# Retiming of the attention start-up and closing sequences, with score tiles packed into fewer PSUM banks and one query tile moved to another SBUF pool

A Trainium2 kernel in Tile, reviewed for correctness before it was run.

## The reference

~~~python
import math
import jax, jax.numpy as jnp
from jax import lax
import numpy as np
D_MODEL = 1024
BATCH = 1
SEQ = 512
DEPTH = 2
CONV_A_WIDTH = 512
CONV_A_KERNEL = 31
CONV_B_WIDTH = 512
CONV_B_KERNEL = 3
N_HEADS = 8
HEAD_DIM = 64
V_HEAD_DIM = 2 * HEAD_DIM
ATTN_QK_WIDTH = N_HEADS * 2 * HEAD_DIM
ATTN_V_WIDTH = N_HEADS * V_HEAD_DIM
Q_BLOCK = 128
ROPE_THETA = 10000.0
N_BRANCHES = 3
D_FF = 4 * D_MODEL
N_ADA = 6
NORM_EPS = 1e-6
IN_SIZES = (2 * CONV_A_WIDTH,
            3 * CONV_B_WIDTH,
            ATTN_QK_WIDTH,
            ATTN_QK_WIDTH,
            ATTN_V_WIDTH,
            N_BRANCHES * D_MODEL)
D_IN_PROJ = sum(IN_SIZES)
IN_SPLITS = tuple(int(s) for s in np.cumsum(IN_SIZES)[:-1])
kernel_name = "hybrid_conv_shortconv_diffattn_block"
def rmsnorm(x, g):
    xf = x.astype(jnp.float32)
    y = xf * lax.rsqrt(jnp.mean(xf * xf, axis=-1, keepdims=True) + NORM_EPS)
    return (y * g.astype(jnp.float32)).astype(x.dtype)
def layernorm(x, g, b):
    xf = x.astype(jnp.float32)
    mu = jnp.mean(xf, axis=-1, keepdims=True)
    var = jnp.mean(jnp.square(xf - mu), axis=-1, keepdims=True)
    y = (xf - mu) * lax.rsqrt(var + NORM_EPS)
    return (y * g.astype(jnp.float32) + b.astype(jnp.float32)).astype(x.dtype)
def modulate(h, shift, scale):
    return h * (1.0 + scale[:, None, :]) + shift[:, None, :]
def causal_depthwise_conv(x, w):
    k = w.shape[0]
    return lax.conv_general_dilated(
        x, w[:, None, :].astype(x.dtype), window_strides=(1,), padding=[(k - 1, 0)],
        dimension_numbers=('NWC', 'WIO', 'NWC'), feature_group_count=x.shape[-1])
def rope_tables(positions, dtype):
    inv_freq = ROPE_THETA ** (-jnp.arange(0, HEAD_DIM, 2, dtype=jnp.float32) / HEAD_DIM)
    ang = positions.astype(jnp.float32)[..., None] * inv_freq
    cos = jnp.cos(ang)[:, :, None, None, :].astype(dtype)
    sin = jnp.sin(ang)[:, :, None, None, :].astype(dtype)
    return cos, sin
def apply_rope(t, cos, sin):
    t1, t2 = jnp.split(t, 2, axis=-1)
    return jnp.concatenate([t1 * cos - t2 * sin, t2 * cos + t1 * sin], axis=-1)
def diff_attention(q, k, v, lam, subln_g, lambda_init):
    bsz, seq = q.shape[0], q.shape[1]
    scale = HEAD_DIM ** -0.5
    outs = []
    for i in range(seq // Q_BLOCK):
        lo, hi = i * Q_BLOCK, (i + 1) * Q_BLOCK
        qb, kb, vb = q[:, lo:hi], k[:, :hi], v[:, :hi]
        s = jnp.einsum('bqhcd,bkhcd->bhcqk', qb, kb).astype(jnp.float32) * scale
        mask = (lo + jnp.arange(Q_BLOCK))[:, None] >= jnp.arange(hi)[None, :]
        p = jax.nn.softmax(jnp.where(mask, s, -jnp.inf), axis=-1)
        a = p[:, :, 0] - lam * p[:, :, 1]
        outs.append(jnp.einsum('bhqk,bkhd->bqhd', a.astype(vb.dtype), vb))
    o = jnp.concatenate(outs, axis=1)
    o = rmsnorm(o, subln_g) * (1.0 - lambda_init)
    return o.reshape(bsz, seq, N_HEADS * V_HEAD_DIM)
def setup_inputs(seed: int = 0) -> dict:
    key = jax.random.key(seed)
    ks = iter(jax.random.split(key, 32))
    f32 = jnp.float32
    def nrm(shape, scale):
        return jax.random.normal(next(ks), shape, f32) * scale
    def gain(shape):
        return 1.0 + nrm(shape, 0.02)
    L, D = DEPTH, D_MODEL
    x = jax.random.normal(next(ks), (BATCH, SEQ, D), f32)
    c = jax.random.normal(next(ks), (BATCH, D), f32)
    offset = jax.random.randint(next(ks), (BATCH, 1), 0, SEQ, dtype=jnp.int32)
    positions = (offset + jnp.arange(SEQ, dtype=jnp.int32)[None, :]).astype(jnp.int32)
    return {
        "x": x,
        "c": c,
        "positions": positions,
        "w_ada": nrm((L, D, N_ADA * D), 0.5 * D ** -0.5),
        "b_ada": nrm((L, N_ADA * D), 0.02),
        "norm_mix_g": gain((L, D)),
        "w_in": nrm((L, D, D_IN_PROJ), D ** -0.5),
        "conv_a_w": nrm((L, CONV_A_KERNEL, CONV_A_WIDTH), CONV_A_KERNEL ** -0.5),
        "conv_a_b": nrm((L, CONV_A_WIDTH), 0.02),
        "ln_a_g": gain((L, CONV_A_WIDTH)),
        "ln_a_b": nrm((L, CONV_A_WIDTH), 0.02),
        "w_a_out": nrm((L, CONV_A_WIDTH, D), CONV_A_WIDTH ** -0.5),
        "conv_b_w": nrm((L, CONV_B_KERNEL, CONV_B_WIDTH), CONV_B_KERNEL ** -0.5),
        "w_b_out": nrm((L, CONV_B_WIDTH, D), CONV_B_WIDTH ** -0.5),
        "lam_q1": nrm((L, HEAD_DIM), 0.1),
        "lam_k1": nrm((L, HEAD_DIM), 0.1),
        "lam_q2": nrm((L, HEAD_DIM), 0.1),
        "lam_k2": nrm((L, HEAD_DIM), 0.1),
        "subln_g": gain((L, V_HEAD_DIM)),
        "w_c_out": nrm((L, ATTN_V_WIDTH, D), ATTN_V_WIDTH ** -0.5),
        "w_out": nrm((L, D, D), D ** -0.5),
        "norm_mlp_g": gain((L, D)),
        "w_ff1": nrm((L, D, D_FF), D ** -0.5),
        "w_ff2": nrm((L, D_FF, D), D_FF ** -0.5),
        "final_g": gain((D,)),
    }
def reference(x, c, positions, w_ada, b_ada, norm_mix_g, w_in, conv_a_w, conv_a_b,
              ln_a_g, ln_a_b, w_a_out, conv_b_w, w_b_out, lam_q1, lam_k1, lam_q2,
              lam_k2, subln_g, w_c_out, w_out, norm_mlp_g, w_ff1, w_ff2, final_g):
    bsz, seq, _ = x.shape
    cos, sin = rope_tables(positions, x.dtype)
    c_act = jax.nn.silu(c)
    for l in range(DEPTH):
        lambda_init = 0.8 - 0.6 * math.exp(-0.3 * l)
        ada = jnp.einsum('bd,de->be', c_act, w_ada[l]) + b_ada[l]
        sh_m, sc_m, g_m, sh_f, sc_f, g_f = jnp.split(ada, N_ADA, axis=-1)
        h = modulate(rmsnorm(x, norm_mix_g[l]), sh_m, sc_m)
        proj = jnp.einsum('bsd,de->bse', h, w_in[l])
        a_in, b_in, q, k, v, gate_pre = jnp.split(proj, IN_SPLITS, axis=-1)
        a = jax.nn.glu(a_in, axis=-1)
        a = causal_depthwise_conv(a, conv_a_w[l]) + conv_a_b[l]
        a = jax.nn.silu(layernorm(a, ln_a_g[l], ln_a_b[l]))
        y_a = jnp.einsum('bsc,cd->bsd', a, w_a_out[l])
        bg, cg, xb = jnp.split(b_in, 3, axis=-1)
        y_b = jnp.einsum('bsc,cd->bsd', bg * causal_depthwise_conv(cg * xb, conv_b_w[l]), w_b_out[l])
        q = apply_rope(q.reshape(bsz, seq, N_HEADS, 2, HEAD_DIM), cos, sin)
        k = apply_rope(k.reshape(bsz, seq, N_HEADS, 2, HEAD_DIM), cos, sin)
        v = v.reshape(bsz, seq, N_HEADS, V_HEAD_DIM)
        lam = (jnp.exp(jnp.sum(lam_q1[l].astype(jnp.float32) * lam_k1[l].astype(jnp.float32)))
               - jnp.exp(jnp.sum(lam_q2[l].astype(jnp.float32) * lam_k2[l].astype(jnp.float32)))
               + lambda_init)
        o = diff_attention(q, k, v, lam, subln_g[l], lambda_init)
        y_c = jnp.einsum('bsc,cd->bsd', o, w_c_out[l])
        g_a, g_b, g_c = jnp.split(jax.nn.sigmoid(gate_pre), N_BRANCHES, axis=-1)
        merged = g_a * y_a + g_b * y_b + g_c * y_c
        x = x + g_m[:, None, :] * jnp.einsum('bsd,de->bse', merged, w_out[l])
        h = modulate(rmsnorm(x, norm_mlp_g[l]), sh_f, sc_f)
        f = jnp.square(jax.nn.relu(jnp.einsum('bsd,df->bsf', h, w_ff1[l])))
        x = x + g_f[:, None, :] * jnp.einsum('bsf,fd->bsd', f, w_ff2[l])
    return rmsnorm(x, final_g)
_drawn_inputs = setup_inputs
def setup_inputs(seed=0):
    import zlib
    import numpy as np
    out = dict(_drawn_inputs(seed))
    spreads = {}
    factors = {'norm_mix_g': 4.813,
     'conv_a_b': 64.0,
     'ln_a_g': 200.0,
     'ln_a_b': 200.0,
     'lam_q1': 3.419,
     'lam_k1': 12.233,
     'lam_q2': 3.21,
     'lam_k2': 4.491,
     'subln_g': 200.0,
     'norm_mlp_g': 21.234,
     'final_g': 25.121}
    for name, (base, spread) in spreads.items():
        noise = np.random.default_rng([zlib.crc32(name.encode()), seed]).standard_normal(out[name].shape)
        drawn = base * np.exp(spread * noise) if base else spread * noise
        out[name] = __import__('jax').numpy.asarray(drawn.astype(out[name].dtype))
    for name, factor in factors.items():
        out[name] = (out[name] * factor).astype(out[name].dtype)
    return out
~~~

## The kernel before

This version passed the check below.

Parts that the change does not touch are left out, as marked.

~~~python
import heapq
import math
from contextlib import ExitStack
import concourse.bass as bass
import concourse.tile as tile
from concourse import mybir
from concourse.masks import make_identity
from concourse._compat import with_exitstack
F32 = mybir.dt.float32
F32R = mybir.dt.float32r
I32 = mybir.dt.int32
AF = mybir.ActivationFunctionType
ALU = mybir.AluOpType
AX = mybir.AxisListType
P = 128
D = 1024
S = 512
L = 2
KD = D // P
NTB = S // P
NH = 8
DFF = 4096
CA_K = 31
CB_K = 3
EPS = 1e-6
NEG = -1.0e30
NF = 3
STEP = 4096
WDELAY = 1
LAM = 2
ON_DVE = ((2, 3), (1, 5), (8, 3), (3, 7))
START = (
    "i0 a0 y1 x1 a1 a2 y0 i1 y2 a3 v0 a4 x2 v7 y3 a5 v5 e0 y4 y7 y6 y5 v3 n h2 d0 r0 h0 l2 z "
    "h3 a6 l0 s0 c0 h1 l3 l1 x6 b t0 q0 m0 e1 d1 h4 x4 h7 l4 h6 e2 r1 l6 p2 p3 s1 a7 c1 p0 t1 "
    "p1 q1 r2 h5 d2 h8 m1 h9 s2 c2 l5 p6 h12 p5 h11 l8 l7 t2 e3 p4 d3 p7 h13 q2 m2 r3 l11 l9 "
    "l12 h10 l10 h14 s3 c3 p8 h15 t3 i2 l14 p11 p9 l15 q3 m3 p10 p12 l13 h16 p13 l16 p14 p15"
)
QSTEP, COMB, AWAIT, PWAIT, PERIOD = 2, 2, 3, 4, 9
CPACE, ADA0, ADA1, APACE = 0.71, 2.36, 2.19, 1.62
ADA_BR = 0
FIRST = 2
RWAIT = 2
RDELAY = (0, 1, 1)
CLOSE_MLP = (
    "P1a0 P0a0 P0a1 R0a P2a0 P2a1 R2a P1a1 S2a R1a S1a S0a P0b0 P0b1 C0a X0 V0a R0b P1b0 B0a "
    "P1b1 U3a U0a P2b0 U2a R1b L0a L3a U1a P2b1 U5a L2a L1a X1 F0a0 F1a0 R2b S0b U4a S1b U7a "
    "S2b C0b U6a L5a L4a V0b L6a F2a0 B0b L7a U1b U0b U3b U2b F1a1 L0b L1b L3b U6b F0a1 L2b "
    "U4b F2a1 U5b F0b0 U7b L4b F1b0 L5b L6b L7b F0b1 F2b0 F1b1 X2 F2b1"
)
CLOSE_MIX = (
    "P1a0 P0a0 P0a1 R0a P2a0 P2a1 R2a P1a1 S2a R1a S1a S0a P0b0 P0b1 C0a X0 V0a R0b P1b0 B0a "
    "P1b1 U3a U0a P2b0 U2a R1b L0a L3a U1a P2b1 U5a L2a L1a X1 F0a0 F1a0 R2b S0b U4a S1b U7a "
    "S2b C0b U6a L5a L4a V0b L6a F2a0 B0b L7a U1b U0b U3b U2b F1a1 L0b L1b L3b U6b F0a1 L2b "
    "U4b F2a1 U5b F0b0 U7b L4b F1b0 L5b L6b L7b F0b1 F2b0 F1b1 X2 F2b1"
)
C_BADA, C_NMIX, C_NMLP, C_CAB, C_LNG, C_LNB, C_CBW, C_SUB, C_FG = 0, 48, 56, 64, 68, 72, 76, 88, 89
NROW = 97
SH_M, SC_M, G_M, SH_F, SC_F, G_F = range(6)
@with_exitstack
def kernel_body(
    ctx: ExitStack,
    tc: tile.TileContext,
    x, c, positions, w_ada, b_ada, norm_mix_g, w_in, conv_a_w, conv_a_b,
    ln_a_g, ln_a_b, w_a_out, conv_b_w, w_b_out, lam_q1, lam_k1, lam_q2,
    lam_k2, subln_g, w_c_out, w_out, norm_mlp_g, w_ff1, w_ff2, final_g,
    rope_c, out,
):
    nc = tc.nc
    V, A, T, G = nc.vector, nc.scalar, nc.tensor, nc.gpsimd
    PS = bass.MemoryType.PSUM
    const = ctx.enter_context(tc.tile_pool(name="const", bufs=1))
    xpool = ctx.enter_context(tc.tile_pool(name="xpool", bufs=1))
    slots = ctx.enter_context(tc.tile_pool(name="slots", bufs=1))
    wraw = ctx.enter_context(tc.tile_pool(name="wraw", bufs=2))
    wpool = ctx.enter_context(tc.tile_pool(name="wpool", bufs=3))
    adap = ctx.enter_context(tc.tile_pool(name="adap", bufs=3))
    small = ctx.enter_context(tc.tile_pool(name="small", bufs=4))
    psum = ctx.enter_context(tc.tile_pool(name="psum", bufs=1, space=PS))
    cnt = [0]
    def nm(s):
        cnt[0] += 1
        return f"{s}{cnt[0]}"
    SLOTS = dict(h=16, qk=16, o=8, v=8, at=5, cv=8, f=7)
    def slot(tag, dt=F32, shape=None):
        return slots.tile(shape or [P, S], dt, tag=tag, name=nm(tag), bufs=SLOTS[tag])
    def ftile(dt=F32, shape=None):
        return slot("f", dt, shape)
    def ps_mm():
        return psum.tile([P, S], F32, tag="mm", name=nm("mm"), bufs=3)
    def ps_s():
        return psum.tile([P, S], F32, tag="s", name=nm("s"), bufs=2)
    def ps_t():
        return psum.tile([P, S], F32, tag="t", name=nm("t"), bufs=3)
    def stile(n, dt=F32):
        return small.tile([P, n], dt, tag="st", name=nm("st"), bufs=24)
    tasks = []
    clock = [0, 0, 0]
    def spawn(g, delay=0):
        heapq.heappush(tasks, (clock[0] + delay, clock[1], g))
        clock[1] += 1
    def run_due():
        while tasks and tasks[0][0] <= clock[0]:
            g = heapq.heappop(tasks)[2]
            try:
                d = next(g)
            except StopIteration:
                continue
            spawn(g, max(1, d))
    def step():
        clock[0] += 1
        run_due()
    def mm(ps, lhsT, rhs, start, stop, n):
        T.matmul(ps, lhsT, rhs, start=start, stop=stop)
        clock[2] += n
        if clock[2] >= STEP:
            clock[2] -= STEP
            step()
    def pacer(p):
        left = 0.0
        while True:
            left += p()
            n = int(left)
            left -= n
            yield n
    ident = const.tile([P, P], F32, name="ident")
    make_identity(nc, ident)
    inv1024 = const.tile([P, 1], F32, name="inv1024")
    V.memset(inv1024, 1.0 / D)
    inv512 = const.tile([P, 1], F32, name="inv512")
    V.memset(inv512, 1.0 / 512)
    ones1 = const.tile([P, 1], F32, name="ones1")
    V.memset(ones1, 1.0)
    nhalf = const.tile([P, 4], F32, name="nhalf")
    V.memset(nhalf, -0.5)
    mask = const.tile([P, S], F32, name="mask")
    G.memset(mask, 0.0)
    G.affine_select(
        out=mask[:, 384:512], in_=mask[:, 384:512], pattern=[[-1, 128]],
        compare_op=ALU.is_ge, fill=NEG, base=0, channel_multiplier=1,
    )
    prm, caw = {}, {}
    written = set()
    def params(l, eng=None):
        prm[l] = const.tile([P, NROW], F32, name=f"prm{l}")
        groups = (
            (
                (C_BADA, 48, b_ada[l].rearrange("(a p) -> a p", p=P)),
                (C_NMIX, 8, norm_mix_g[l].rearrange("(a p) -> a p", p=P)),
            ),
            (
                (C_NMLP, 8, norm_mlp_g[l].rearrange("(a p) -> a p", p=P)),
                (C_CAB, 4, conv_a_b[l].rearrange("(a p) -> a p", p=P)),
                (C_LNG, 4, ln_a_g[l].rearrange("(a p) -> a p", p=P)),
                (C_LNB, 4, ln_a_b[l].rearrange("(a p) -> a p", p=P)),
                (C_CBW, 12, conv_b_w[l].rearrange("k (a p) -> (k a) p", p=P)),
                (C_SUB, 1, subln_g[l].rearrange("(a p) -> a p", p=P)),
                (C_FG, 8, final_g.rearrange("(a p) -> a p", p=P)),
            ),
        )
        for gi, grp in enumerate(groups):
            c0, n = grp[0][0], sum(g[1] for g in grp)
            prow = ftile(F32, [n, P])
            for r0, m_, src in grp:
                G.dma_start(prow[r0 - c0 : r0 - c0 + m_, :], src)
            yield 15
            pt = ps_t()
            T.transpose(pt[:, :n], prow, ident[:n, :n])
            yield 1
            V.tensor_copy(prm[l][:, c0 : c0 + n], pt[:, :n])
            written.add((l, gi))
            yield 1
        V.tensor_scalar(out=subg[:, l : l + 1], in0=prm[l][:, C_SUB : C_SUB + 1],
                        scalar1=1.0 - lam_init[l], scalar2=None, op0=ALU.mult)
        written.add((l, "sub"))
    def taps(l):
        crow = ftile(F32, [CA_K * 4, P])
        G.dma_start(crow, conv_a_w[l].rearrange("k (a p) -> (k a) p", p=P))
        yield 4
        pt = ps_t()
        T.transpose(pt[:, : CA_K * 4], crow, ident[: CA_K * 4, : CA_K * 4])
        yield 5
        caw[l] = const.tile([P, CA_K * 4], F32, name=f"caw{l}")
        V.tensor_scalar(out=caw[l], in0=pt[:, : CA_K * 4], scalar1=0.5, scalar2=None, op0=ALU.mult)
    lam_init = [0.8 - 0.6 * math.exp(-0.3 * l) for l in range(L)]
    nlam = const.tile([P, 2], F32, name="nlam")
    subg = const.tile([P, 2], F32, name="subg")
    def lambdas():
        lq, lk = slot("at", F32, [1, L, 2, 64]), slot("at", F32, [1, L, 2, 64])
        for j, (a, b) in enumerate(((lam_q1, lam_k1), (lam_q2, lam_k2))):
            G.dma_start(lq[:, :, j, :], a[None, :, :])
            G.dma_start(lk[:, :, j, :], b[None, :, :])
        yield 15
        V.tensor_tensor(lq, lq, lk, op=ALU.mult)
        ls, le, ll = stile(4), stile(4), stile(2)
        V.tensor_reduce(out=ls[0:1, :], in_=lq.rearrange("p l j d -> p (l j) d"), op=ALU.add, axis=AX.X)
        ones = ftile(F32, [1, P])
        V.memset(ones, 1.0)
        yield 1
        A.activation(le[0:1, :], ls[0:1, :], AF.Exp)
        yield 1
        for l in range(L):
            V.scalar_tensor_tensor(
                out=ll[0:1, l : l + 1], in0=le[0:1, 2 * l + 1 : 2 * l + 2], scalar=-lam_init[l],
                in1=le[0:1, 2 * l : 2 * l + 1], op0=ALU.add, op1=ALU.subtract)
        yield 2
        pt = ps_t()
        T.matmul(pt[:, 0:2], ones, ll[0:1, :], start=True, stop=True)
        yield 1
        V.tensor_copy(nlam, pt[:, 0:2])
        written.add("lam")
    ada = [const.tile([P, 48], F32, name=f"ada{l}") for l in range(L)]
    gsc = [const.tile([P, 16], F32, name=f"gsc{l}") for l in range(L)]
    cact = const.tile([P, 8], F32, name="cact")
    ada_known = [set() for _ in range(L)]
    def ada_done(l, q, n, sm):
        v = q // 8
        dst = ada[l][:, q : q + n]
        ada_known[l].update(range(q, q + n))
        assert (l, 1 if v == SC_F else 0) in written and (l, 0) in written
        V.tensor_tensor(dst, sm, prm[l][:, C_BADA + q : C_BADA + q + n], op=ALU.add)
        if v in (SC_M, SC_F):
            f = (0 if v == SC_M else 8) + q % 8
            g0 = (C_NMIX if v == SC_M else C_NMLP) + q % 8
            V.scalar_tensor_tensor(out=gsc[l][:, f : f + n], in0=dst, scalar=1.0,
                                   in1=prm[l][:, g0 : g0 + n], op0=ALU.add, op1=ALU.mult)
        if v == G_M:
            V.tensor_scalar(out=dst, in0=dst, scalar1=0.5, scalar2=None, op0=ALU.mult)
    def ada_product(part, r, k):
        if k == 0:
            V.tensor_scalar(out=part, in0=r, scalar1=cact[:, 0:1], scalar2=None, op0=ALU.mult)
        else:
            V.scalar_tensor_tensor(out=part, in0=r, scalar=cact[:, k : k + 1], in1=part,
                                   op0=ALU.mult, op1=ALU.add)
    def ada_task(vs, pace):
        todo = [(l, v, half, k) for l, v in vs for half in range(2) for k in range(8)]
        raw, fetched = [], [0]
        def fetch():
            if fetched[0] == len(todo):
                return
            l, v, half, k = todo[fetched[0]]
            fetched[0] += 1
            r = adap.tile([P, 512], F32, tag="araw", name=nm("araw"))
            nc.sync.dma_start(r, w_ada[l, k * P : k * P + P, v * D + half * 512 : v * D + half * 512 + 512])
            raw.append(r)
        def total(part, l, q):
            yield 1
            pt = ps_t()
            for j in range(4):
                T.transpose(pt[:, j * P : (j + 1) * P], part[:, j * P : (j + 1) * P], ident)
            fetch()
            yield 1
            sm = stile(4)
            V.tensor_reduce(out=sm, in_=pt.rearrange("p (a b) -> p a b", a=4), op=ALU.add, axis=AX.X)
            ada_done(l, q, 4, sm)
        for _ in range(3):
            fetch()
        yield 6
        pc = pacer(pace)
        for l, v, half, k in todo:
            while hold[0] or not raw:
                yield 1
            r = raw.pop(0)
            if k == 0:
                part = r
            ada_product(part, r, k)
            if k:
                fetch()
            if k == 7:
                spawn(total(part, l, v * 8 + half * 4))
            n = next(pc)
            if n:
                yield n
    def wspecs(l):
        s = []
        wi = w_in[l]
        for hp in range(NH // 2):
            s.append(((wi, 2560 + hp * 256, 8), (wi, 3584 + hp * 256, 8)))
            s.append((wi, 4608 + hp * 256, -8))
        for j in range(2):
            s.append((wi, j * 256, 8))
            s.append((wi, 512 + j * 256, 8))
        for j in range(2):
            for base in (1536, 2048, 1024):
                s.append((wi, base + j * 256, 8))
        for br, wb, kk in ((2, w_c_out, 8), (1, w_b_out, 4), (0, w_a_out, 4)):
            for j in range(4):
                s.append(((wi, 5632 + br * 1024 + j * 256, 8), (wb[l], j * 256, kk)))
        for j in range(4):
            s.append((w_out[l], j * 256, 8))
        for ch in range(4):
            last = l == L - 1 and ch == 3
            s += [(w_ff1[l], ch * 1024 + j * 256, 8) for j in range(4)]
            s += [(w_ff2[l][ch * 1024 : (ch + 1) * 1024, :], j * 256, -8 if last else 8) for j in range(4)]
        return s
    specs, chunks = [], []
    for l in range(L):
        for sp in wspecs(l):
            grp = sp if isinstance(sp[0], tuple) else (sp,)
            chunks += [(len(specs) + g, hh) for hh in range(2) for g in range(len(grp))]
            specs += grp
    raws, wready = [], []
    wnext, spare = [0], set()
    def raw_issue():
        if len(raws) < len(specs):
            src, c0, kk = specs[len(raws)]
            raw = wraw.tile([P, 8, 256], F32, tag="raw", name=nm("raw"))
            nc.sync.dma_start(raw[:, : abs(kk), :],
                              src[:, c0 : c0 + 256].rearrange("(k p) e -> p k e", p=P))
            raws.append(raw)
    def w_split(extra=None):
# ... lines 311 to 321 left out
        if extra:
            half = [P, n_k // 2] + shape[2:]
            his = [slot(extra, F32R, half) for _ in range(2)]
            parts = [(hf, rs[:, i * half[1] : (i + 1) * half[1], :]) for i, hf in enumerate(his)]
        else:
            hi = wpool.tile(shape, F32R, tag="wh", name=nm("wh"))
# ... lines 328 to 331 left out
        if extra:
            los = [slot(extra, F32R, half) for _ in range(2)]
        else:
            lo = wpool.tile(shape, F32R, tag="wl", name=nm("wl"))
# ... lines 336 to 347 left out
    PASSES = ((0, 0), (0, 1), (1, 0))
# ... lines 349 to 379 left out
    def rstd(ms, n):
        v = stile(n)
        V.tensor_scalar(out=v, in0=ms[:, :n], scalar1=EPS, scalar2=None, op0=ALU.add)
        return rsqrt_small(v, n)
    def split(src, res, tags=("qk", "qk")):
        hi = slot(tags[0], F32R)
        A.copy(hi, src)
        yield 1
        lo = slot(tags[1], F32R)
        V.tensor_tensor(lo, src, hi.bitcast(F32), op=ALU.subtract)
        res.append((hi, lo))
    xT = [xpool.tile([P, S], F32, name=f"xT{k}") for k in range(KD)]
# ... lines 392 to 409 left out
    def new_h():
        return [(slot("h", F32R), slot("h", F32R)) for _ in range(KD)]
    def resid(e, g, pp, t0=0, t1=S):
        V.scalar_tensor_tensor(out=xT[e][:, t0:t1], in0=pp[:, t0:t1], scalar=g[:, e : e + 1],
# ... lines 414 to 422 left out
    def closing(lg, v, act, l, f, evac):
        acc = slot("cv")
        hold[0] = False
        assert all(v * 8 + e in ada_known[lg] for e in range(KD))
# ... lines 427 to 464 left out
        def follow(i, ab, half):
            if i == len(w1):
                w1.append(getw())
                pp.append(ps_mm() if i == 2 else ps_s())
            proj(pp[i], w1[i], h, t0[ab], t0[ab] + 256, 4 * half, 4 * half + 4)
            if ab == "b" and half:
# ... lines 471 to 478 left out
        units = dict(
            P=lambda i, ab, half: proj(pps[i], we[i], act, t0[ab], t0[ab] + 256, 4 * half, 4 * half + 4),
            R=resid_half,
            S=lambda i, ab: next(sq[i, ab], None),
            C=lambda i, ab: col.update({ab: colsum([acc], inv1024, t0[ab], t0[ab] + 256)}),
            V=lambda i, ab: rstd_half(ab),
            B=lambda i, ab: rb.update({ab: bcast(col[ab], 2)}),
            U=high, L=low, F=follow, X=done,
# ... lines 487 to 489 left out
            if s[0] in "PF":
                units[s[0]](n, s[2], int(s[3]))
            elif s[0] == "X":
                done(n)
            else:
                units[s[0]](n, s[2])
        return h
    o2 = out.rearrange("b s d -> (b s) d")
    def ending_prepare(g):
        assert (0, 1) in written
        for j in range(2):
            for n, src in ((0, g), (1, prm[0][:, C_FG : C_FG + 8])):
                pt = ps_t()
                for b in range(4):
                    T.transpose(pt[:, b * P : (b + 1) * P],
                                src[:, 4 * j + b : 4 * j + b + 1].to_broadcast([P, P]), ident)
                yield 1
                rows[n].append(slot("at"))
                A.copy(rows[n][j], pt)
                yield 1
        for b in range(NTB):
            for j in range(2):
                pt = ps_t()
                for k in range(4):
                    T.transpose(pt[:, k * P : (k + 1) * P],
                                xT[4 * j + k][:, b * P : (b + 1) * P], ident)
                yield 1
                t = slot("cv")
                A.copy(t, pt)
                xn.append(t)
                yield 2
    rows, xn = ([], []), []
    def ending(act):
        ss = [stile(4) for _ in range(NTB)]
        pre = [stile(1) for _ in range(NTB)]
        nb = [0]
        late = []
        def scale0(b, y):
            A.activation(xn[2 * b], xn[2 * b], AF.Copy, scale=y)
            nc.sync.dma_start(o2[b * P : (b + 1) * P, 0:512], xn[2 * b])
        def scale1(b, y):
            V.tensor_scalar(out=xn[2 * b + 1], in0=xn[2 * b + 1], scalar1=y[:, 0:1], scalar2=None,
                            op0=ALU.mult)
            nc.sync.dma_start(o2[b * P : (b + 1) * P, 512:1024], xn[2 * b + 1])
        def last(b, j, pp):
            cs = slice(j % 2 * 256, j % 2 * 256 + 256)
            xt = xn[2 * b + j // 2][:, cs]
            t, t2 = ftile(), ftile()
            V.tensor_tensor(t[:, :256], pp[:, :256], rows[0][j // 2][:, cs], op=ALU.mult)
            V.tensor_tensor(t[:, 256:], xt, t[:, :256], op=ALU.add)
            A.activation(t2[:, :256], t[:, 256:], AF.Square, accum_out=ss[b][:, j : j + 1])
            if j < 3:
                V.tensor_tensor(xt, t[:, 256:], rows[1][j // 2][:, cs], op=ALU.mult)
            if j == 2:
                V.tensor_reduce(out=pre[b], in_=ss[b][:, :3], op=ALU.add, axis=AX.X)
                V.tensor_scalar(out=pre[b], in0=pre[b], scalar1=1.0 / D, scalar2=EPS,
                                op0=ALU.mult, op1=ALU.add)
            if j == 3:
                if late:
                    scale1(*late.pop())
                v = stile(1)
                V.scalar_tensor_tensor(out=v, in0=ss[b][:, 3:4], scalar=1.0 / D, in1=pre[b],
                                       op0=ALU.mult, op1=ALU.add)
                y = rsqrt_small(v, 1)
                V.tensor_tensor(xt, t[:, 256:], rows[1][j // 2][:, cs], op=ALU.mult)
                scale0(b, y)
                if b == NTB - 1:
                    scale1(b, y)
                else:
                    late.append((b, y))
        def some(pp, b, half, w):
            for k in range(4):
                for i, (x_, y_) in enumerate(PASSES):
                    mm(pp[:, :256], act[4 * half + k][x_][:, b * P : (b + 1) * P], w[y_][k],
                       half == 0 and k == 0 and i == 0, half == 1 and k == 3 and i == 2, 256)
        def bank():
            nb[0] += 1
            return ps_mm() if nb[0] % 5 < 3 else ps_s()
        for j in range(3):
            w = getw()
            pps = [bank() for _ in range(NTB)]
            for b in range(NTB):
                some(pps[b], b, 0, w)
            release(w)
            w = getw()
            for b in range(NTB):
                some(pps[b], b, 1, w)
                last(b, j, pps[b])
            release(w)
        w = [getw(), getw()]
        for b in range(NTB):
            pp = bank()
            for half in range(2):
                some(pp, b, half, w[half])
            last(b, 3, pp)
    cos_t = const.tile([P, S], F32, name="cos_t")
    sin_t = const.tile([P, S], F32, name="sin_t")
    def rope(pp, res, j):
        t, sw = ftile(), ftile()
        A.copy(t, pp)
        for q in range(4):
            nc.sync.dma_start(sw[32 * q : 32 * q + 32, :], t[32 * (q ^ 1) : 32 * (q ^ 1) + 32, :])
        yield 1
        u = ftile()
        V.tensor_tensor(u, t, cos_t, op=ALU.mult)
        yield 2
        V.tensor_tensor(sw, sw, sin_t, op=ALU.mult)
        V.tensor_tensor(u, u, sw, op=ALU.add)
        yield 1
        d0, d1 = slot("qk", F32R), slot("qk", F32R)
        A.copy(d0, u)
        A.copy(d1[64:, :], u[64:, :])
        yield 1
        if j % 2 == 0:
            e0, e1 = slot("qk", F32R), slot("qk", F32R)
            V.tensor_tensor(e0, u, d0.bitcast(F32), op=ALU.subtract)
            V.tensor_tensor(e1[64:, :], u[64:, :], d1[64:, :].bitcast(F32), op=ALU.subtract)
            moves = ((d0, d0, d1, d1), (e0, e0, e1, e1))
            parts = (d0, d1, e0, e1)
        else:
            lo = u.bitcast(F32R)
            V.tensor_tensor(lo, u, d0.bitcast(F32), op=ALU.subtract)
            moves = ((d0, u, d1, u),)
            parts = (d0, d1)
        for a0, b0, a1, b1 in moves:
            nc.sync.dma_start(a0[64:, :].bitcast(F32), b0[:64, :].bitcast(F32))
            nc.sync.dma_start(a1[:64, :].bitcast(F32), b1[64:, :].bitcast(F32))
        yield RWAIT
        res.append(parts)
    def values(pp, res):
        yield from split(pp, res, ("v", "v"))
    def softmax(l, i, sps, l0, a):
        n = (i + 1) * P
        yield 1
        nb = stile(2)
        p = []
        for cc in range(2):
            pp = slot("cv")
            V.tensor_tensor_reduce(
                out=pp[:, :n], in0=sps[cc][:, :n], in1=mask[:, S - n :], op0=ALU.add,
                op1=ALU.min, scale=-0.125, scalar=3.0e38, accum_out=nb[:, cc : cc + 1])
            p.append(pp)
        yield 1
        s1 = stile(1)
        for cc in range(2):
            A.activation(p[cc][:, :n], p[cc][:, :n], AF.Exp, bias=nb[:, cc : cc + 1],
                         scale=-1.0, accum_out=l0[:, i : i + 1] if cc == 0 else s1)
        yield COMB
        r = stile(1)
        assert "lam" in written
        V.reciprocal(r, s1)
        V.scalar_tensor_tensor(out=r, in0=r, scalar=nlam[:, l : l + 1], in1=l0[:, i : i + 1],
                               op0=ALU.mult, op1=ALU.mult)
        V.scalar_tensor_tensor(out=p[0][:, :n], in0=p[1][:, :n], scalar=r[:, 0:1],
                               in1=p[0][:, :n], op0=ALU.mult, op1=ALU.add)
        a.append(p[0])
    def weights_t(pt, n, hi, lo):
        yield 1
        A.copy(hi[:, :n], pt[:, :n])
        yield 1
        V.tensor_tensor(lo[:, :n], pt[:, :n], hi[:, :n].bitcast(F32), op=ALU.subtract)
    def attend(l, hd, q, k, v, res):
        a = []
        l0 = stile(4)
        for i in range(NTB):
            n = (i + 1) * P
            sps = [ps_s(), ps_s()]
            blk = slice(i * P, (i + 1) * P)
            for cc in range(2):
                T.matmul(sps[cc][:, :n], q[cc][:, blk], k[cc][:, :n], start=True, stop=False)
                T.matmul(sps[cc][:, :n], q[2 + cc][:, blk], k[cc][:, :n], start=False, stop=True)
            spawn(softmax(l, i, sps, l0, a))
            yield QSTEP
        yield AWAIT
        tiles = [None] * NTB
        groups = ((0,), (1, 3), (2,))
        for gi, js in enumerate(groups):
            pt = ps_t()
            off = 0
            hi, lo = slot("at", F32R) if js[0] < 2 else None, slot("at", F32R)
            w2 = 2 * P
            if js[0] == 2:
                hi, lo = lo[:, :w2], lo[:, w2:]
            for j in js:
                w = S - j * P
                for i in range(j, NTB):
                    T.transpose(pt[:, off + (i - j) * P : off + (i - j + 1) * P],
                                a[i][:, j * P : (j + 1) * P], ident)
                tiles[j] = (hi[:, off : off + w], lo[:, off : off + w])
                off += w
            spawn(weights_t(pt, off, hi, lo))
            if gi:
                yield 1
        yield PWAIT
        po = ps_t()
        for j in range(NTB):
            for i, (x_, y_) in enumerate(PASSES):
                c0 = j % 2 * 256 + hd % 2 * P
                T.matmul(po[:, j * P :], v[j // 2][x_][:, c0 : c0 + P], tiles[j][y_],
                         start=j == 0 and i == 0, stop=j == NTB - 1 and i == 2)
        yield 1
        of = slot("o")
        A.copy(of, po)
        yield 1
        pt = ps_t()
        for b in range(NTB):
            T.transpose(pt[:, b * P : (b + 1) * P], of[:, b * P : (b + 1) * P], ident)
        while waiting:
            waiting.pop(0)()
        yield 1
        ss = stile(4)
        for b in range(NTB):
            A.activation(pt[:, b * P : (b + 1) * P], pt[:, b * P : (b + 1) * P], AF.Square,
                         scale=128.0**-0.5, accum_out=ss[:, b : b + 1])
        yield 4
        e = stile(4)
        G.tensor_tensor(e, l0, l0, op=ALU.mult)
        G.tensor_scalar(out=e, in0=e, scalar1=EPS, scalar2=None, op0=ALU.mult)
        G.tensor_tensor(e, e, ss, op=ALU.add)
        y = rsqrt_small(e, 4)
        def scaled(rb):
            yield 1
            assert (l, "sub") in written
            V.scalar_tensor_tensor(out=of, in0=of, scalar=subg[:, l : l + 1], in1=rb,
                                   op0=ALU.mult, op1=ALU.mult)
            res[hd] = of
        waiting.append(lambda: spawn(scaled(bcast(y, 4))))
        if hd == NH - 1:
            yield 2
            while waiting:
                waiting.pop(0)()
    waiting = []
    def mixer(l, h, qk, nfirst):
        oh = [None] * NH
        oo, glu, cv, yb, ya = [], [], [None] * 4, [], []
        pairs = []
        def heads():
            for hd in range(NH):
                while len(pairs) <= hd // 2 or len(pairs[hd // 2][0]) < hd % 2 * 2 + 2:
                    yield 1
                if hd == 0 and FIRST:
                    yield FIRST
                qk, v2 = pairs[hd // 2]
                spawn(attend(l, hd, qk[hd % 2 * 2], qk[hd % 2 * 2 + 1], v2, oh))
                yield PERIOD
        spawn(heads())
        for hp in range(NH // 2):
            if hp:
                qk, nfirst = [], 0
            v2 = []
            pairs.append((qk, v2))
            for j in range(nfirst, 4):
                product(h, rope, qk, j)
            wv = [getw(), getw()]
            for bb in range(2):
                pp = ps_mm()
                for b in range(2):
                    ts_ = slice((2 * bb + b) * P, (2 * bb + b + 1) * P)
                    for k in range(KD):
                        for i, (x_, y_) in enumerate(PASSES):
                            mm(pp[:, b * 256 : b * 256 + 256], h[k][x_][:, ts_],
                               wv[k // 4][y_][k % 4],
                               k == 0 and i == 0, k == KD - 1 and i == 2, 256)
                spawn(values(pp, v2))
            release(wv[0])
            release(wv[1], WDELAY + 3)
        def heads_split():
            for hd in range(NH):
                while oh[hd] is None:
                    yield 1
                yield from split(oh[hd], oo)
                yield 1
        spawn(heads_split(), 8)
        def conv():
            assert (l, 1) in written
            pc = pacer(lambda: pace["conv"])
            for j in range(4):
                while len(glu) <= j:
                    yield 1
                ac = cv[j] = slot("cv")
                for s in range(CA_K):
                    kk = CA_K - 1 - s
# ... lines 772 to 831 left out
        def gate_a(pp, p1, i):
            th = slot("v")
            A.activation(th, pp, AF.Tanh, scale=0.5)
            yield 4
# ... lines 836 to 877 left out
        def gate(pp, br, e, tg):
            t = slot("at") if br == 0 and e < 5 else ftile()
            A.activation(t, pp, AF.Tanh, scale=0.5)
            tg.append(t)
# ... lines 882 to 911 left out
    def ff_tags(ch, j):
        return ("qk", "qk") if ch % 2 == 0 else ("o", "o") if j < 4 else ("v", "v")
    def mlp(l, h, f, nfirst):
        g = ada[l][:, G_F * 8 : G_F * 8 + 8]
# ... lines 916 to 939 left out
    rc = const.tile([P, 2], F32, name="rc")
    A.dma_start(rc, rope_c)
    posi = slot("at", I32)
    nc.sync.dma_start(posi, positions.to_broadcast([P, S]))
    prm_task = params(0)
# ... lines 945 to 947 left out
    for hh in range(2):
        for i in range(NTB):
            t = xin[2 * i + hh] = slot("cv")
            nc.sync.dma_start(t, x2[i * P : (i + 1) * P, hh * 512 : (hh + 1) * 512])
    stage = iter(["qk"] * 16 + ["o"] * 8 + ["v"] * 8)
    def fetch(v, qt):
        res = []
        for j in range(4):
            r = slot(next(stage), F32, [P, 2, 256])
            nc.sync.dma_start(r, w_ada[0, 256 * j : 256 * j + 256, v * D + qt * 256 : v * D + qt * 256 + 256]
                              .rearrange("(k p) e -> p k e", p=P))
            res.append(r)
        return res
    raws += [wraw.tile([P, 8, 256], F32, tag="raw", name=nm("raw")) for _ in range(2)]
# ... lines 962 to 972 left out
    V.tensor_tensor(cact, ct, pt[:, :8], op=ALU.mult)
    ang, n_ = slot("at"), slot("at")
    C1 = 6.28125
    C2 = 0.0019350051879882812
    C3 = 2.0 * math.pi - C1 - C2
    MAGIC = 12582912.0
    PI = 3.1415925
# ... lines 980 to 1000 left out
    parts = [adap.tile([P, 512], F32, tag="araw", name=nm("part")) for _ in range(2)]
# ... lines 1002 to 1046 left out
    def warm(n):
        pt = ps_s()
        for i in range(n):
            T.matmul(pt[:, :P], ident, ident, start=True, stop=True)
    def rms():
# ... lines 1052 to 1054 left out
        box["y0"] = rstd(ms, 4)
    w1, qk, q_rows, q_cols, w_tasks = [], [], {}, {}, []
    first = {}
    box = {}
    ang_task, lam_task = angles(), lambdas()
    w_parts = []
    for i in range(4):
        if i < 3:
            both = [[wpool.tile([P, 8, P], F32R, tag=t, name=nm(t))] for t in ("wh", "wl")]
        else:
            both = [[slot("cv", F32R, [P, 4, P]) for _ in range(2)] for _ in range(2)]
        w_parts.append(both)
        w1.append([[tl[:, k, :] for tl in tiles for k in range(8 // len(tiles))] for tiles in both]
# ... lines 1068 to 1089 left out
    def first_product(qt, i):
        if qt == 0:
            first[i] = ps_mm() if i in (0, 3) else ps_s()
        if qt == 3 and i == 0:
            clock[2] = 0
# ... lines 1095 to 1097 left out
        if qt == 3:
            release(w1[i])
            spawn(rope(first[i], qk, i))
            run_due()
    def rows_scale(qt):
# ... lines 1103 to 1134 left out
    for l in range(L):
        merged = mixer(l, h, qk, NF if l else 4)
        f = []
        h = closing(l, G_M, merged, l, 1,
# ... lines 1139 to 1142 left out
        if l + 1 < L:
            qk = []
            h = closing(l, G_F, f, l + 1, 0, lambda pp, i: rope(pp, qk, i))
    ending(f)
    while tasks:
        step()
_INS = ['x', 'c', 'positions', 'w_ada', 'b_ada', 'norm_mix_g', 'w_in', 'conv_a_w', 'conv_a_b',
        'ln_a_g', 'ln_a_b', 'w_a_out', 'conv_b_w', 'w_b_out', 'lam_q1', 'lam_k1', 'lam_q2',
        'lam_k2', 'subln_g', 'w_c_out', 'w_out', 'norm_mlp_g', 'w_ff1', 'w_ff2', 'final_g']
_OUTS = [((1, 512, 1024), 'float32')]
def kernel(**inputs):
# ... lines 1154 to 1160 left out
    for name in _INS:
        a = _np.ascontiguousarray(inputs[name])
        arrays[f"in_{name}_dram"] = a
        args.append(nc.dram_tensor(f"in_{name}_dram", a.shape, _mybir.dt.from_np(a.dtype), kind="ExternalInput").ap())
    inv_freq = 10000.0 ** (-_np.arange(0, 64, 2, dtype=_np.float64) / 64)
    rope_c = _np.stack([_np.tile(inv_freq, 4), _np.tile(_np.repeat([-1.0, 1.0], 32), 2)], 1).astype(_np.float32)
    arrays["rope_c_dram"] = _np.ascontiguousarray(rope_c)
    args.append(nc.dram_tensor("rope_c_dram", rope_c.shape, _mybir.dt.float32, kind="ExternalInput").ap())
    for i, (shape, dtype) in enumerate(_OUTS):
        dt = _mybir.dt.from_np(_np.dtype(dtype))
        args.append(nc.dram_tensor(f"out_{i}_dram", shape, dt, kind="ExternalOutput").ap())
# ... lines 1172 to 1177 left out
~~~

## The change

The change aims to shorten the stretches where the matmul engine waits. For the two narrow query blocks, both score maps go into one PSUM bank, so more blocks can be in flight in the two `s` buffers. The second low-order query tile moves from the crowded `qk` slots to the `araw` ring that the modulation weights use. Start delays in `heads`, `lambdas` and `rope`, and the tail of the two closing orders, are retuned to match.

~~~diff
--- before.py
+++ after.py
@@ -37,22 +37,22 @@
 )
 QSTEP, COMB, AWAIT, PWAIT, PERIOD = 2, 2, 3, 4, 9
 CPACE, ADA0, ADA1, APACE = 0.71, 2.36, 2.19, 1.62
 ADA_BR = 0
-FIRST = 2
+FIRST = 4
 RWAIT = 2
 RDELAY = (0, 1, 1)
 CLOSE_MLP = (
     "P1a0 P0a0 P0a1 R0a P2a0 P2a1 R2a P1a1 S2a R1a S1a S0a P0b0 P0b1 C0a X0 V0a R0b P1b0 B0a "
     "P1b1 U3a U0a P2b0 U2a R1b L0a L3a U1a P2b1 U5a L2a L1a X1 F0a0 F1a0 R2b S0b U4a S1b U7a "
-    "S2b C0b U6a L5a L4a V0b L6a F2a0 B0b L7a U1b U0b U3b U2b F1a1 L0b L1b L3b U6b F0a1 L2b "
-    "U4b F2a1 U5b F0b0 U7b L4b F1b0 L5b L6b L7b F0b1 F2b0 F1b1 X2 F2b1"
+    "S2b C0b U6a L5a L4a V0b L6a F2a0 L7a F1a1 B0b U0b U1b U2b U3b L0b L1b F0a1 L2b L3b U4b U5b "
+    "F2a1 U6b U7b F0b0 L4b L5b F1b0 L6b L7b F0b1 F2b0 F1b1 X2 F2b1"
 )
 CLOSE_MIX = (
     "P1a0 P0a0 P0a1 R0a P2a0 P2a1 R2a P1a1 S2a R1a S1a S0a P0b0 P0b1 C0a X0 V0a R0b P1b0 B0a "
     "P1b1 U3a U0a P2b0 U2a R1b L0a L3a U1a P2b1 U5a L2a L1a X1 F0a0 F1a0 R2b S0b U4a S1b U7a "
-    "S2b C0b U6a L5a L4a V0b L6a F2a0 B0b L7a U1b U0b U3b U2b F1a1 L0b L1b L3b U6b F0a1 L2b "
-    "U4b F2a1 U5b F0b0 U7b L4b F1b0 L5b L6b L7b F0b1 F2b0 F1b1 X2 F2b1"
+    "S2b C0b U6a L5a L4a V0b L6a F2a0 L7a F1a1 B0b U0b U1b U2b U3b L0b L1b F0a1 L2b L3b U4b U5b "
+    "F2a1 U6b U7b F0b0 L4b L5b F1b0 L6b L7b F0b1 F2b0 F1b1 X2 F2b1"
 )
 C_BADA, C_NMIX, C_NMLP, C_CAB, C_LNG, C_LNB, C_CBW, C_SUB, C_FG = 0, 48, 56, 64, 68, 72, 76, 88, 89
 NROW = 97
 SH_M, SC_M, G_M, SH_F, SC_F, G_F = range(6)
@@ -201,9 +201,9 @@
         for l in range(L):
             V.scalar_tensor_tensor(
                 out=ll[0:1, l : l + 1], in0=le[0:1, 2 * l + 1 : 2 * l + 2], scalar=-lam_init[l],
                 in1=le[0:1, 2 * l : 2 * l + 1], op0=ALU.add, op1=ALU.subtract)
-        yield 2
+        yield 4
         pt = ps_t()
         T.matmul(pt[:, 0:2], ones, ll[0:1, :], start=True, stop=True)
         yield 1
         V.tensor_copy(nlam, pt[:, 0:2])
@@ -591,18 +591,18 @@
             nc.sync.dma_start(sw[32 * q : 32 * q + 32, :], t[32 * (q ^ 1) : 32 * (q ^ 1) + 32, :])
         yield 1
         u = ftile()
         V.tensor_tensor(u, t, cos_t, op=ALU.mult)
-        yield 2
+        yield 3
         V.tensor_tensor(sw, sw, sin_t, op=ALU.mult)
         V.tensor_tensor(u, u, sw, op=ALU.add)
         yield 1
         d0, d1 = slot("qk", F32R), slot("qk", F32R)
         A.copy(d0, u)
         A.copy(d1[64:, :], u[64:, :])
         yield 1
         if j % 2 == 0:
-            e0, e1 = slot("qk", F32R), slot("qk", F32R)
+            e0, e1 = slot("qk", F32R), adap.tile([P, S], F32R, tag="araw", name=nm("qe"))
             V.tensor_tensor(e0, u, d0.bitcast(F32), op=ALU.subtract)
             V.tensor_tensor(e1[64:, :], u[64:, :], d1[64:, :].bitcast(F32), op=ALU.subtract)
             moves = ((d0, d0, d1, d1), (e0, e0, e1, e1))
             parts = (d0, d1, e0, e1)
@@ -652,9 +652,10 @@
         a = []
         l0 = stile(4)
         for i in range(NTB):
             n = (i + 1) * P
-            sps = [ps_s(), ps_s()]
+            sps = [ps_s()]
+            sps.append(ps_s() if n > 256 else sps[0][:, n:])
             blk = slice(i * P, (i + 1) * P)
             for cc in range(2):
                 T.matmul(sps[cc][:, :n], q[cc][:, blk], k[cc][:, :n], start=True, stop=False)
                 T.matmul(sps[cc][:, :n], q[2 + cc][:, blk], k[cc][:, :n], start=False, stop=True)
~~~

## The check

The check is the build for the chip, then a run in the instruction-level simulator with its race detector on. The run must end, and the outputs must be finite and agree with the reference within bounds. The ways it can end:

A. it passes
B. a data race: two accesses to the same memory (SBUF, PSUM or DRAM) that nothing orders, a PSUM bank conflict among them
C. a semaphore race: a wait that different increments can meet, or an increment or clear that is not ordered with a wait and can change what the wait sees
D. deadlock or hang: instructions wait on each other for ever, whether the build finds the cycle, the simulator stops, or the run times out
E. NaN or inf turns up in an output or on the way
F. wrong values: finite, but they differ from the reference by more than the check allows
G. a read of memory that was never written or still holds another tile's data, or an access out of bounds
H. the build refuses the kernel: no space, an operand or instruction that the hardware rules do not allow, or a check of the builder such as low-precision accumulation
I. the chip stops the program with an error

## The review, before the run

**Shared score bank.** For n = 128 and 256, `sps.append(ps_s() if n > 256 else sps[0][:, n:])` places map 1 in columns n to 2n, at most 512. That is one 2 KiB bank with no overlap.
- The PSUM page of the Trainium skill says a starting matmul clears written-bits over the whole bank but leaves data alone. Group 0 issues both its matmuls before group 1's `start=True`, so no open group loses its bits.
- `values` already runs two consecutive groups in the halves of one bank and reads both afterwards.
- Both maps are one tile, so same-bank accesses are serialized. The VectorE reads in `softmax` are written after all four matmuls and wait for them. Columns past 2n are never read.
- For n = 384 and 512 the old two-tile form remains.

**Move of e1.** `adap.tile([P, S], F32R, tag="araw", ...)` has the ring's existing size, 2 KiB per partition, so no space is added. VectorE writes the upper half as F32R and the second `moves` entry fills the lower half by DMA. The matmul reads a fully written tile, as before. `qk` demand falls from 12 to 10 tiles per head pair, which also eases the 16 tiles that `heads_split` needs later.

**Slots in `araw`, the least trusted place.** The ring has three slots, and `ada_task` keeps one accumulating `part` plus raws.
- A rope's e1 appears 6 steps after its spawn. A pair takes 18 steps and heads start 9 apart, so two or three e1 tiles can overlap in code order.
- With `part` and two e1 tiles resident, the next weight fetch waits for a head's score matmuls. `part` needs later raws, so this is the possible cycle. `total` also takes a `t` bank and an `st` tile, which later attention tiles of those tags must follow.
- Before the convolution accumulators start, `cv` fits.
- A raw waiting on an e1 is freed by its product, which needs only `cact` and `part`. At the last head one slot beside `part` and e1 is free again.
- A cycle would need a `total` placed just before a head's third softmax, with one of its raws behind the next head's e1. That window is a few steps per 18-step pair. The spawn point of `ada_task` is not shown, so this is not fully closed. It would surface at build.

**Delays.**
- `lambdas` writes `nlam` 2 steps later. Head 0 starts 3 steps later: 1 from `rope` and 2 from `FIRST`. The margin of `assert "lam" in written` therefore grows by one.
- `ones` in `f` lives two steps longer, and a rope's `sw` and `u` one step longer. Overlapping ropes peak near 6 of 7 `f` slots.
- `po` of a head is written at start + 17 and the next head's transposes at start + 20, unchanged.
- Ropes still append in j order because all lengthen equally.
- The last head's output moves about 3 steps later, well ahead of the c branch, which follows 60 more steps of products.

**Closing orders.**
- Each new order holds U0b–U7b, L0b–L7b, L7a, B0b and every F unit exactly once.
- F1a1, F0a1 and F2a1 follow L4a–L7a. F0b0 follows U and L of 0–3b. F0b1 follows U and L of 4–7b. B0b precedes every Ub.
- Each follower runs a0, a1, b0, b1, so its two groups in one bank stay sequential.
- At most four U units await their L, as before.
- X1 and X2 keep their places.

**Numerics.** The operands and accumulation order of each product are unchanged.

Chances: A 79%, B 2%, C 1%, D 10%, E 1%, F 3%, G 1%, H 3%, I 0%.

Forecast: A

## The result

The version deadlocked.

~~~text
DeadlockException: Deadlock detected!
Tile f152_699 (needed by I-700, InstTensorTensor from kernel.py::594) is waiting for a slot of tag 'f' of pool 'slots' (bufs=7); all of that tag's slots are held by f130_625, f134_640, f136_647, f143_668, f147_676, f148_680, f149_681.
If the tiles on a line above must be live at the same time, raise bufs= for their tag or give some of them another tag.
  line 1173, in kernel: with _tile.TileContext(nc) as tc:
~~~

## The repair

A later version passed the same check. Against the failing version:

~~~diff
--- before.py
+++ after.py
@@ -34,18 +34,19 @@
     "h3 a6 l0 s0 c0 h1 l3 l1 x6 b t0 q0 m0 e1 d1 h4 x4 h7 l4 h6 e2 r1 l6 p2 p3 s1 a7 c1 p0 t1 "
     "p1 q1 r2 h5 d2 h8 m1 h9 s2 c2 l5 p6 h12 p5 h11 l8 l7 t2 e3 p4 d3 p7 h13 q2 m2 r3 l11 l9 "
     "l12 h10 l10 h14 s3 c3 p8 h15 t3 i2 l14 p11 p9 l15 q3 m3 p10 p12 l13 h16 p13 l16 p14 p15"
 )
 QSTEP, COMB, AWAIT, PWAIT, PERIOD = 2, 2, 3, 4, 9
 CPACE, ADA0, ADA1, APACE = 0.71, 2.36, 2.19, 1.62
 ADA_BR = 0
 FIRST = 4
 RWAIT = 2
+SWAIT = 4
 RDELAY = (0, 1, 1)
 CLOSE_MLP = (
     "P1a0 P0a0 P0a1 R0a P2a0 P2a1 R2a P1a1 S2a R1a S1a S0a P0b0 P0b1 C0a X0 V0a R0b P1b0 B0a "
     "P1b1 U3a U0a P2b0 U2a R1b L0a L3a U1a P2b1 U5a L2a L1a X1 F0a0 F1a0 R2b S0b U4a S1b U7a "
     "S2b C0b U6a L5a L4a V0b L6a F2a0 L7a F1a1 B0b U0b U1b U2b U3b L0b L1b F0a1 L2b L3b U4b U5b "
     "F2a1 U6b U7b F0b0 L4b L5b F1b0 L6b L7b F0b1 F2b0 F1b1 X2 F2b1"
 )
 CLOSE_MIX = (
     "P1a0 P0a0 P0a1 R0a P2a0 P2a1 R2a P1a1 S2a R1a S1a S0a P0b0 P0b1 C0a X0 V0a R0b P1b0 B0a "
@@ -583,23 +584,22 @@
                 some(pp, b, half, w[half])
             last(b, 3, pp)
     cos_t = const.tile([P, S], F32, name="cos_t")
     sin_t = const.tile([P, S], F32, name="sin_t")
     def rope(pp, res, j):
         t, sw = ftile(), ftile()
         A.copy(t, pp)
         for q in range(4):
             nc.sync.dma_start(sw[32 * q : 32 * q + 32, :], t[32 * (q ^ 1) : 32 * (q ^ 1) + 32, :])
-        yield 1
-        u = ftile()
-        V.tensor_tensor(u, t, cos_t, op=ALU.mult)
-        yield 3
+        yield SWAIT
         V.tensor_tensor(sw, sw, sin_t, op=ALU.mult)
+        V.tensor_tensor(t, t, cos_t, op=ALU.mult)
+        u = t
         V.tensor_tensor(u, u, sw, op=ALU.add)
         yield 1
         d0, d1 = slot("qk", F32R), slot("qk", F32R)
         A.copy(d0, u)
         A.copy(d1[64:, :], u[64:, :])
         yield 1
         if j % 2 == 0:
             e0, e1 = slot("qk", F32R), adap.tile([P, S], F32R, tag="araw", name=nm("qe"))
             V.tensor_tensor(e0, u, d0.bitcast(F32), op=ALU.subtract)
~~~

## Which parts matter

Each of these was run through the same check:

- only the part of the repair at lines 43 to 43 (from `RDELAY = (0, 1, 1)`) of the failing version: deadlocked, as before

## Why

The waiter is I-700 at `kernel.py::594`. By the diff's line numbers, that line is `V.tensor_tensor(u, t, cos_t, op=ALU.mult)` in `rope`, the first write of `u`. The tag `f` has `f=7` slots. A rope takes three of them: `t` and `sw` at its start, then `u`.

**Which rope.** The waiting rope's `t` and `sw` must both be held and were created back to back. Only f148_680 and f149_681 fit.

Line 1095 to 1097 is left out. Assume there that a quarter product is 2 k × 3 passes of 512 columns. `clock[2] = 0` is set before the quarter with i = 0, and a step takes 4096 columns. The step then falls after the second matmul of i = 1, the fourth of i = 2 and the sixth of i = 3. The numbers agree:
- f134_640 is `u` of rope 0. One multiply and four matmuls (641 to 645) follow, then `t` of rope 1 (646) and its `sw`, f136_647.
- f143_668 and f147_676 fit `u` of rope 1 and `ones` in `lambdas`. The printed code does not settle which is which, and the count below does not depend on it. One VectorE instruction (the multiply or the memset) and two matmuls (677 to 679) follow, then `t` of rope 2, f148_680.
- f130_625 is then `sw` of rope 0, and f152_699 is `u` of rope 2.

**Order.** Let rope 0 start at step c. Ropes 1 and 2 start at c+1 and c+2, and `u` of rope 2 comes at c+3. By then the code has first-written `sw0, u0, sw1, u1, ones, t2, sw2`, which is seven tiles. The `t` of ropes 0 and 1 are already free.

With `yield 3`, rope 0's `V.tensor_tensor(u, u, sw, op=ALU.add)`, which frees `sw0`, is written at c+4, after the waiter. With `yield 2` it was due at c+3. `tasks` orders equal due times by push order, and rope 0 pushed first, so `sw0` went before `u2` and the count was exactly seven. The extra step makes eight.

**The cycle.** The seven holders come first in code, then the waiter I-700, then the work that frees the holders. Every holder's release needs a VectorE instruction that is I-700 itself or is written after it:
- the `sw` and `u` tiles need the sine products, the adds and the `e0`, `e1` or `lo` subtractions;
- `ones` needs the operation that fills `ll` for its matmul;
- `t2` needs I-700.

I-700 waits for a slot, and that later VectorE work did not get ahead of it.

**Repair.** `V.tensor_tensor(t, t, cos_t, op=ALU.mult)` with `u = t` removes the third tile. At rope 2 the same count is then seven, with no eighth request. In `rope`, a VectorE instruction no longer makes the first write of an `f` tile. A later `t` or `sw` that must wait does so on a ScalarE copy or a DMA, while VectorE can still free slots. This is a cure. `yield SWAIT` with 4 keeps the old total of 1 + 3.

The line `SWAIT = 4` alone changes nothing, since no failing code uses it, and the run with it deadlocked as before. By this count the order of the two products is not what cures it (not run by itself).

The shared score bank, `e1` in `araw`, `FIRST = 4`, the `yield 4` in `lambdas` and the new closing orders all remain in the passing version. `ones` occupies a slot, but with its old delay it would also have been live at c+3.

Restoring `yield 2` in `rope` is the smallest other repair by this count (not run).

**Not settled.** No run isolates `yield 3`. The rule that kept VectorE work behind the waiter is not printed. A strict code-order count for rope 3 also gives eight in the earlier passing version, so the order between engines matters there and the count alone is no exact predictor.

## On a chip

Nothing wrong would reach the chip. The exception is raised while the kernel is built, at `with _tile.TileContext(nc) as tc:`, so no program for the chip comes out; this rests on the tool message.

## The review in hindsight

The step that failed is this: "`ones` in `f` lives two steps longer, and a rope's `sw` and `u` one step longer. Overlapping ropes peak near 6 of 7 `f` slots." It names the right tag and both lengthened lifetimes, but the peak is stated without a count. A figure that low fits the steady spacing, where a full product of 24 matmuls of 512 columns puts ropes three steps apart.

The start-up was not counted. `first_product` spawns a rope at `qt == 3` for each i, and `START` ends `p12 l13 h16 p13 l16 p14 p15`, so four ropes follow quarter products instead of full ones. The exact length of a quarter is in lines left out, but that spacing alone called for a separate count. With ropes one step apart, `yield 3` moves rope 0's add behind rope 2's `u`. Then `sw0, u0, sw1, u1, t2, sw2` and `u2` already make seven, and one `ones` makes eight. When `ones` appears is not fixed by the printed code, but a count of seven of seven without it should have ended the claim of a spare slot.

The only cycle that the review left open was in the `araw` ring, which the message does not mention and whose new use for `e1` the passing version keeps.

## What to carry to other kernels

When a delay between two stages of a repeated task is lengthened, recount the live tiles of every tag it holds at the tightest spacing of the task, which may be the start-up and not the steady state, and add the other users of the tag. Write down the code order at each step: one extra step can move the instruction that frees a slot behind the instruction that needs it. A temporary that can be written in place over a dead input removes the request altogether.
